# Dilated attention: splitting the two heads' probability transposes between the DMA crossbar and the tensor engine

A Trainium2 kernel in raw Bass, reviewed for correctness before it was run.

## The reference

~~~python
import math
import jax, jax.numpy as jnp
from jax import lax
import numpy as np
D_MODEL = 1024
BATCH = 1
SEQ = 256
DEPTH = 2
N_HEADS = 16
HEAD_DIM = D_MODEL // N_HEADS
N_A_LAYERS = DEPTH // 2
N_B_LAYERS = DEPTH - N_A_LAYERS
Q_BLOCK = 128
DILATED_GROUPS = ((128, 1), (512, 4), (2048, 16))
N_GROUPS = len(DILATED_GROUPS)
NUM_BUCKETS = 32
MAX_DISTANCE = 2048
D_FF = -(-8 * D_MODEL // (3 * 256)) * 256
RMS_EPS = 1e-6
NEG_INF = -1e30
kernel_name = "yoco_stickbreak_dilated_hybrid"
def rms_norm(x, g):
    xf = x.astype(jnp.float32)
    y = xf * lax.rsqrt(jnp.mean(xf * xf, axis=-1, keepdims=True) + RMS_EPS)
    return (y * g.astype(jnp.float32)).astype(x.dtype)
def swiglu(x, w_gate_up, w_down):
    gate, up = jnp.split(x @ w_gate_up, 2, axis=-1)
    return (jax.nn.silu(gate) * up) @ w_down
def stick_breaking_attention(q, k, v):
    b, h, s, dh = q.shape
    nb = s // Q_BLOCK
    scale = dh ** -0.5
    kf = k.astype(jnp.float32)
    vf = v.astype(jnp.float32)
    qb = q.reshape(b, h, nb, Q_BLOCK, dh).transpose(2, 0, 1, 3, 4)
    key_pos = jnp.arange(s)
    def one_block(args):
        q_blk, j = args
        z = jnp.einsum('bhqd,bhkd->bhqk', q_blk.astype(jnp.float32), kf) * scale
        q_pos = j * Q_BLOCK + jnp.arange(Q_BLOCK)
        strict = key_pos[None, :] < q_pos[:, None]
        log_stay = jnp.where(strict, jax.nn.log_sigmoid(-z), 0.0)
        after = jnp.concatenate([log_stay[..., 1:], jnp.zeros_like(log_stay[..., :1])], axis=-1)
        log_a = jax.nn.log_sigmoid(z) + lax.cumsum(after, axis=3, reverse=True)
        a = jnp.where(strict, jnp.exp(log_a), 0.0)
        return jnp.einsum('bhqk,bhkd->bhqd', a, vf)
    out = lax.map(one_block, (qb, jnp.arange(nb)))
    return out.transpose(1, 2, 0, 3, 4).reshape(b, h, s, dh).astype(q.dtype)
def mixer_a(xn, w_qkv, w_o):
    b, s, _ = xn.shape
    qkv = (xn @ w_qkv).reshape(b, s, 3, N_HEADS, HEAD_DIM)
    q = qkv[:, :, 0].transpose(0, 2, 1, 3)
    k = qkv[:, :, 1].transpose(0, 2, 1, 3)
    v = qkv[:, :, 2].transpose(0, 2, 1, 3)
    o = stick_breaking_attention(q, k, v)
    return o.transpose(0, 2, 1, 3).reshape(b, s, D_MODEL) @ w_o
def to_strided_blocks(t, dilation):
    b, s, h, dh = t.shape
    L = s // dilation
    nb = -(-L // Q_BLOCK)
    t = t.reshape(b, L, dilation, h, dh).transpose(0, 2, 3, 1, 4)
    t = jnp.pad(t, ((0, 0), (0, 0), (0, 0), (0, nb * Q_BLOCK - L), (0, 0)))
    return t.reshape(b, dilation, h, nb, Q_BLOCK, dh)
def banded_keys(kb):
    prev = jnp.concatenate([jnp.zeros_like(kb[:, :, :, :1]), kb[:, :, :, :-1]], axis=3)
    return jnp.concatenate([prev, kb], axis=4)
def from_strided_blocks(t, s):
    b, d, h, nb, blk = t.shape[:5]
    rest = t.shape[5:]
    L = s // d
    t = t.reshape((b, d, h, nb * blk) + rest)[:, :, :, :L]
    t = jnp.moveaxis(t, 3, 1)
    return t.reshape((b, s, h) + rest)
def relative_bucket(distance):
    max_exact = NUM_BUCKETS // 2
    n = jnp.maximum(distance, 0)
    large = max_exact + (jnp.log(jnp.maximum(n, 1).astype(jnp.float32) / max_exact)
                         / math.log(MAX_DISTANCE / max_exact)
                         * (NUM_BUCKETS - max_exact)).astype(jnp.int32)
    large = jnp.minimum(large, NUM_BUCKETS - 1)
    return jnp.where(n < max_exact, n, large)
def dilated_group_attention(qb, kk, vv, rel_bias, window, dilation):
    nb = qb.shape[3]
    w_sub = window // dilation
    scale = HEAD_DIM ** -0.5
    i = jnp.arange(Q_BLOCK)[:, None]
    m = jnp.arange(2 * Q_BLOCK)[None, :]
    rel = Q_BLOCK + i - m
    band = (rel >= 0) & (rel <= w_sub)
    blk = jnp.arange(nb)[:, None, None]
    valid = band[None] & (blk * Q_BLOCK - Q_BLOCK + m[None] >= 0)
    bias = rel_bias[relative_bucket(rel * dilation)]
    bias = jnp.transpose(bias, (2, 0, 1))[:, None].astype(jnp.float32)
    s = jnp.einsum('brhnqd,brhnkd->brhnqk', qb.astype(jnp.float32), kk.astype(jnp.float32)) * scale + bias
    s = jnp.where(valid, s, NEG_INF)
    lse = jax.nn.logsumexp(s, axis=-1)
    p = jnp.exp(s - lse[..., None])
    o = jnp.einsum('brhnqk,brhnkd->brhnqd', p, vv.astype(jnp.float32))
    return o, lse
def shared_kv_from(x, g_kv, w_kv):
    b, s, _ = x.shape
    kv = (rms_norm(x, g_kv) @ w_kv).reshape(b, s, N_GROUPS, 2, N_HEADS, HEAD_DIM)
    out = []
    for g, (_, dilation) in enumerate(DILATED_GROUPS):
        out.append(banded_keys(to_strided_blocks(kv[:, :, g, 0], dilation)))
        out.append(banded_keys(to_strided_blocks(kv[:, :, g, 1], dilation)))
    return out
def mixer_b(xn, shared_kv, w_q, w_o, rel_bias):
    b, s, _ = xn.shape
    q = (xn @ w_q).reshape(b, s, N_GROUPS, N_HEADS, HEAD_DIM)
    outs, lses = [], []
    for g, (window, dilation) in enumerate(DILATED_GROUPS):
        qb = to_strided_blocks(q[:, :, g], dilation)
        o, lse = dilated_group_attention(qb, shared_kv[2 * g], shared_kv[2 * g + 1], rel_bias, window, dilation)
        outs.append(from_strided_blocks(o, s))
        lses.append(from_strided_blocks(lse, s))
    o = jnp.stack(outs, axis=0)
    lse = jnp.stack(lses, axis=0)
    wts = jax.nn.softmax(lse, axis=0)
    o = jnp.sum(wts[..., None] * o, axis=0)
    return o.reshape(b, s, D_MODEL).astype(xn.dtype) @ w_o
def setup_inputs(seed: int = 0) -> dict:
    key = jax.random.key(seed)
    ks = jax.random.split(key, 12)
    f32 = jnp.float32
    d = D_MODEL
    x = jax.random.normal(ks[0], (BATCH, SEQ, d), f32)
    norm_gains = 1.0 + 0.1 * jax.random.normal(ks[1], (DEPTH, 4, d), f32)
    w_qkv_a = jax.random.normal(ks[2], (N_A_LAYERS, d, 3 * d), f32) * d ** -0.5
    w_o_a = jax.random.normal(ks[3], (N_A_LAYERS, d, d), f32) * d ** -0.5
    g_kv = 1.0 + 0.1 * jax.random.normal(ks[4], (d,), f32)
    w_kv_b = jax.random.normal(ks[5], (d, N_GROUPS * 2 * d), f32) * d ** -0.5
    w_q_b = jax.random.normal(ks[6], (N_B_LAYERS, d, N_GROUPS * d), f32) * d ** -0.5
    w_o_b = jax.random.normal(ks[7], (N_B_LAYERS, d, d), f32) * d ** -0.5
    rel_bias = 0.5 * jax.random.normal(ks[8], (NUM_BUCKETS, N_HEADS), f32)
    w_gate_up = jax.random.normal(ks[9], (DEPTH, d, 2 * D_FF), f32) * d ** -0.5
    w_down = jax.random.normal(ks[10], (DEPTH, D_FF, d), f32) * D_FF ** -0.5
    return {"x": x, "norm_gains": norm_gains, "w_qkv_a": w_qkv_a, "w_o_a": w_o_a,
            "g_kv": g_kv, "w_kv_b": w_kv_b, "w_q_b": w_q_b, "w_o_b": w_o_b,
            "rel_bias": rel_bias, "w_gate_up": w_gate_up, "w_down": w_down}
def reference(x, norm_gains, w_qkv_a, w_o_a, g_kv, w_kv_b, w_q_b, w_o_b, rel_bias, w_gate_up, w_down):
    shared_kv = None
    for layer in range(DEPTH):
        g = norm_gains[layer]
        h = rms_norm(x, g[0])
        if layer < N_A_LAYERS:
            h = mixer_a(h, w_qkv_a[layer], w_o_a[layer])
        else:
            if layer == N_A_LAYERS:
                shared_kv = shared_kv_from(x, g_kv, w_kv_b)
            j = layer - N_A_LAYERS
            h = mixer_b(h, shared_kv, w_q_b[j], w_o_b[j], rel_bias)
        x = x + rms_norm(h, g[1])
        h = swiglu(rms_norm(x, g[2]), w_gate_up[layer], w_down[layer])
        x = x + rms_norm(h, g[3])
    return x
_drawn_inputs = setup_inputs
def setup_inputs(seed=0):
    import zlib
    import numpy as np
    out = dict(_drawn_inputs(seed))
    spreads = {}
    factors = {}
    for name, (base, spread) in spreads.items():
        noise = np.random.default_rng([zlib.crc32(name.encode()), seed]).standard_normal(out[name].shape)
        drawn = base * np.exp(spread * noise) if base else spread * noise
        out[name] = __import__('jax').numpy.asarray(drawn.astype(out[name].dtype))
    for name, factor in factors.items():
        out[name] = (out[name] * factor).astype(out[name].dtype)
    return out
~~~

## The kernel before

This version passed the check below.

Parts that the change does not touch are left out, as marked.

~~~python
import math
import numpy as np
import concourse.bass as bass
from concourse import mybir
from contextlib import ExitStack
D = 1024
SEQ = 256
P = 128
NT = SEQ // P
KT = D // P
NH = 16
DH = D // NH
PAIRS = NH // 2
FF = 2816
FC = 256
STEPS = FF // FC
GROUPS = ((128, 1), (512, 4), (2048, 16))
NG = len(GROUPS)
R = GROUPS[1][1]
RUN = SEQ // R
BUCKETS = 32
MAX_DISTANCE = 2048
EPS = 1e-6
SCALE = DH ** -0.5
OUTSIDE = -1e30
LOWEST = -3e38
HALF = D // 2
UNIT = 2048
RAW = 3
CUT = 6
WORK = 6912
HR = P // R
OWN = [(NG - 1) * HR * (t + 1) for t in range(NT)]
WB = [P * (t + 1) + OWN[t] for t in range(NT)]
WS = sum(WB)
PB = (0, 2 * P)
TP = 5 * P
# ... lines 38 to 43 left out
UNITS = FB0 + 3 * STEPS
# ... lines 45 to 70 left out
def build(nc, x, norm_gains, w_qkv_a, w_o_a, g_kv, w_kv_b, w_q_b, w_o_b, rel_bias, w_gate_up, w_down,
          square, mask, select, out):
    F32, F32R, BF16, U16 = mybir.dt.float32, mybir.dt.float32r, mybir.dt.bfloat16, mybir.dt.uint16
    ACT, ALU = mybir.ActivationFunctionType, mybir.AluOpType
    ds = bass.ds
# ... lines 76 to 83 left out
    bias_rows = nc.dram_tensor("bias_rows", [NH, 2 * R - 1, 2 * RUN], F32, kind="Internal").ap()
    with ExitStack() as ctx:
        def sb(name, shape, dt=F32):
            return ctx.enter_context(nc.sbuf_tensor(name, shape, dt))
        def sem(name):
            return ctx.enter_context(nc.semaphore(name))
# ... lines 90 to 107 left out
        expo = sb("expo", [P, 1])
        work = sb("work", [P, WORK])
        end = [0]
        def carve(n, at=None):
            end[0] = (end[0] if at is None else at) + n
            assert end[0] <= WORK
            return work[:, end[0] - n:end[0]]
        gain_in = carve(P, 0)
        select_in = carve(R * 2 * RUN)
# ... lines 117 to 119 left out
        WA = 3 * P
# ... lines 121 to 124 left out
        strict = carve(P)
        at = end[0]
        ell, spl, arg, wts = (carve(2 * WA).rearrange("p (h n) -> p h n", h=2) for _ in range(4))
        in_xkv = [xkv[:, n, :, :].rearrange("p k s -> p (k s)") for n in range(2)]
# ... lines 129 to 133 left out
        post = carve(D, 0)
        delta = carve(D)
        squares = carve(D)
        silu = carve(NT * FC).rearrange("p (t n) -> p t n", t=NT)
        hid_flat = carve(NT * FC)
        hid = hid_flat.rearrange("p (t n) -> p t n", t=NT)
        hid_words = hid_flat.bitcast(U16).rearrange("p (t n w) -> p t w n", t=NT, w=2)
        plane_cols = delta[:, 0:NT * FC].bitcast(U16)
        planes = plane_cols.rearrange("p (w t n) -> p t w n", w=2, t=NT)
        turned_planes = delta[:, NT * FC:2 * NT * FC].bitcast(U16)
        joined_flat = squares[:, 0:NT * FC]
        joined_words = joined_flat.bitcast(U16).rearrange("p (n w) -> p w n", w=2)
        joined = joined_flat.rearrange("p (t f n) -> p t f n", t=NT, f=2)
        qb = carve(NG * SEQ, 0).rearrange("p (g n) -> p g n", g=NG)
        kb = carve(NG * SEQ).rearrange("p (g n) -> p g n", g=NG)
        vown = [carve(R * P).rearrange("p (r n) -> p r n", r=R) for _ in range(2)]
        second = carve(NT * P)
        whole = carve(SEQ)
        first = carve(NT * P)
        vb = [v.rearrange("p (t n) -> p t n", t=NT) for v in (first, second)]
        prob = [carve(TP) for _ in range(2)]
        halves_in = carve(TP)
        turned = prob
        turned_first = [v[:, 0:4 * P].rearrange("p (t x) -> p t x", t=NT)[:, :, 0:P] for v in turned]
        turned_own = [work[:, end[0] - (3 - hh) * TP + P:][:, 0:6 * P].rearrange("p (t x) -> p t x", t=NT)[:, :, 0:P]
                      for hh in range(2)]
        bias = [carve(WS) for _ in range(2)]
        band = carve(NT * SEQ).rearrange("p (t s) -> p t s", t=NT)
        early_band, own_band = (v.rearrange("p (t n) -> p t n", t=NT) for v in (halves_in[:, 0:NT * RUN], ones[:, :]))
        low = ob[:, :, :].rearrange("p t n -> p (t n)")
        def column(first):
            return lambda n, t: stat[:, first + NT * n + t:first + NT * n + t + 1]
        x_sq, x_rs, h_sq0, h_sq1, h_rs = (column(8 * c) for c in range(5))
        h_sq = (h_sq0, h_sq1)
        peak, npeak, total, inv = (stat[:, 40 + 4 * c:44 + 4 * c] for c in range(4))
        ps = ctx.enter_context(nc.psum_tensor("ps", [P, 8 * 512], F32))
        def bank(b, lo=0, n=512):
            return ps[:, 512 * b + lo:512 * b + lo + n]
        def two_heads(b, n):
            return bank(b, 0, 2 * n).rearrange("p (h n) -> p h n", h=2)
        def banks(b, m, n):
            return ps[:, 512 * b:512 * (b + m)].rearrange("p (m n) -> p m n", m=m)[:, :, 0:n]
        landed = [sem(f"landed{r}") for r in range(RAW)]
        hi_made, lo_made = sem("hi_made"), sem("lo_made")
        first_in, first_used = [sem(f"first_in{n}") for n in range(3)], sem("first_used")
        xf_act, xf_dve = sem("xf_act"), sem("xf_dve")
        w_used = sem("w_used")
        x_again = sem("x_again")
        x_in = [sem(f"x_in{t}") for t in range(NT)]
        eye_in, ones_in, later_in, strict_in, gain_in_s, bias_in, mask_in_s = (sem(n) for n in (
            "eye_in", "ones_in", "later_in", "strict_in", "gain_in", "bias_in", "mask_in"))
        post_in, band_in, bias_stored, out_stored = (sem(n) for n in (
            "post_in", "band_in", "bias_stored", "out_stored"))
        zeros_made = sem("zeros_made")
        last_mean = sem("last_mean")
        gain_done, gain_made, bias_done, bias_out_made, mask_made, expo_made = (sem(n) for n in (
            "gain_done", "gain_made", "bias_done", "bias_out_made", "mask_made", "expo_made"))
        x_made, delta_made, xsq_made, hsq_made, xrs_made, hrs_made, mean_made = (sem(n) for n in (
            "x_made", "delta_made", "xsq_made", "hsq_made", "xrs_made", "hrs_made", "mean_made"))
        xt_done, xt_hi, xt_made, diag_made, rows_done, rows_made = (sem(n) for n in (
            "xt_done", "xt_hi", "xt_made", "diag_made", "rows_done", "rows_made"))
        acc_done = sem("acc_done")
        ot_hi, ot_made = sem("ot_hi"), sem("ot_made")
        z_done, r_done, pva_done = (sem(n) for n in ("z_done", "r_done", "pva_done"))
        qka_made, va_made, abs_made, exp_made, ell_made = (sem(n) for n in (
            "qka_made", "va_made", "abs_made", "exp_made", "ell_made"))
        spl_made, spl_masked, spl_hi, spl_cut_made, arg_made, stay_made, wts_made, wts_masked = (sem(n) for n in (
            "spl_made", "spl_masked", "spl_hi", "spl_cut_made", "arg_made", "stay_made", "wts_made", "wts_masked"))
        exact_made = sem("exact_made")
        job_done, qkb_made, vb_made, q1_done = (sem(n) for n in ("job_done", "qkb_made", "vb_made", "q1_done"))
        block_done, low_made, low_used = (sem(n) for n in ("block_done", "low_made", "low_used"))
        bias_made, s_done, sum_made, peak_made, prob_made, inv_made, norm_made, pt_done, pt_made, pvb_done = (
            sem(n) for n in ("bias_made", "s_done", "sum_made", "peak_made", "prob_made", "inv_made", "norm_made",
                             "pt_done", "pt_made", "pvb_done"))
        up0_done, silu_made, hid_made, ht_done, ht_hi, ht_made = (sem(n) for n in (
            "up0_done", "silu_made", "hid_made", "ht_done", "ht_hi", "ht_made"))
        halves_parted, halves_turned, turns_begun = (sem(n) for n in ("halves_parted", "halves_turned", "turns_begun"))
        planes_made, planes_turned, planes_joined = (sem(n) for n in (
            "planes_made", "planes_turned", "planes_joined"))
        block = ctx.enter_context(nc.Block())
        def query_a(p):
            return A0 + (3 * p + 1 if p else 0)
        def value_a(h):
            return A0 + (3 * h if h else 2)
        def size(s):
            return KT * P if s < WOA0 else 4 * NG * P if B0 <= s < WOB0 else UNIT
        def parts(s):
            if B0 <= s < WOB0:
                return NG
            first = FA0 if s < B0 else FB0
            n = s - first
            is_down = n >= 2 and (n - 2) % 3 == 2 or n == 3 * STEPS - 1
            return 1 if n < 0 or is_down else 2
        def arrived(s):
            return 16 * sum(parts(u) for u in range(s % RAW, s + 1, RAW))
        def store(queue, t, r, half=None):
            cols = slice(0, D) if half is None else slice(HALF * half, HALF * half + HALF)
            queue.wait_ge(x_made, 6 * NT + 2 * t + (2 if half is None else half + 1))
            queue.dma_start(by_residue(out[0])[r, t][:, cols], xn[HR * r:HR * r + HR, t, cols]).then_inc(out_stored, 16)
        BLOCK_BANK = (0, 1, 2, 3, 2, 3)
# ... lines 234 to 246 left out
        def _(sp):
# ... lines 248 to 267 left out
            def pair_b(p, j):
                for n, c in enumerate((2, 1, 0) if p == 0 else (0, 1, 2)):
                    for half in range(2):
                        k4, cols = slice(4 * half, 4 * half + 4), ds(j * P + p * P, P)
# ... lines 272 to 334 left out
        def _(pool):
# ... lines 336 to 353 left out
            def head_bias(b, h):
# ... lines 355 to 373 left out
                for t in range(NT):
                    to, blocked = part(bias[b], t), part(mask_b, t)
                    distances = band[:, t, ::-1].rearrange("p (c u n) -> p u c n", c=R, u=NT)
                    pool.tensor_tensor(to[0], blocked[0], distances[:, 0:t + 1], ALU.add)
                    distances = own_[:, t:t + 1, ::-1].rearrange("p o (u n) -> p u o n", u=NT)
                    inst = pool.tensor_tensor(to[1], blocked[1], distances[:, 0:t + 1].broadcast_to(
                        [P, t + 1, NG - 1, HR]), ALU.add)
                inst.then_inc(bias_made, 1)
# ... lines 382 to 386 left out
            pool.wait_ge(bias_out_made, 1)
            found = bias_out[0:NH, :].rearrange("p (r n) -> p r n", r=R)
            pool.dma_start(bias_rows[:, R - 1:2 * R - 1, 0:2 * RUN - 1], found[:, :, 1:2 * RUN]).then_inc(bias_stored, 16)
            pool.dma_start(bias_rows[:, 0:R - 1, 0:2 * RUN - 1], found[:, 1:R, 0:2 * RUN - 1]).then_inc(bias_stored, 16)
            pool.wait_ge(bias_stored, 32)
            pool.wait_ge(mask_made, 1)
# ... lines 393 to 413 left out
        def _(act):
# ... lines 415 to 474 left out
                act.activation(ell, ell, ACT.Ln, bias=1.0).then_inc(ell_made, 1)
                if ahead is not None:
                    ahead()
                if a % 2 == 0:
                    act.wait_ge(w_used, j * 6 + value_a(a + 1) + 1)
                    act.wait_ge(*((pva_done, j * 2 + a) if a else (xrs_made, NT)))
                    for t in range(NT):
                        inst = act.activation(va[:, t, :], bank(2, 2 * P * t, 2 * P), ACT.Copy, scale=x_rs(0, t))
                    inst.then_inc(va_made, 1)
                act.wait_ge(spl_masked, j * 2 + a + 1)
                act.activation(spl_cut[0], spl, ACT.Copy).then_inc(spl_hi, 1)
                between[0]()
                act.wait_ge(stay_made, j * 2 + a + 1)
                act.activation(wts, arg, ACT.Exp).then_inc(wts_made, 1)
                between[1]()
            def attend_b(a, j, hh):
                act.wait_ge(peak_made, j * 4 + 2 * a + hh + 1)
                for t in range(NT):
                    c, cols = 2 * hh + t, slice(PB[t], PB[t] + WB[t])
                    inst = act.activation(prob[hh][:, cols], prob[hh][:, cols], ACT.Exp, bias=npeak[:, c:c + 1],
                                          accum_out=total[:, c:c + 1])
                inst.then_inc(prob_made, 1)
            def transposed_b(hh):
                act.wait_ge(pt_done, hh + 1)
                act.activation(turned[hh][:, 0:4 * P], bank(4 + 2 * hh), ACT.Copy)
                act.activation(turned[hh][:, 4 * P:TP], bank(5 + 2 * hh, 0, P), ACT.Copy).then_inc(pt_made, 1)
            def turn_halves(to, parts_):
                act.dma_start_transpose(to.bitcast(U16).rearrange("p (b n) -> p b n", n=P), parts_.bitcast(U16)
                                        ).then_inc(halves_turned, 16)
            def low_b(p, j, n):
                if n % 3 == 2:
                    act.wait_ge(w_used, j * 12 + B0 + 6 * p + 2 * (n // 3) + 2)
                else:
                    act.wait_ge(block_done, j * 8 + 4 * (p - 1) + 2 * (n // 3) + n % 3 + 1)
                if p >= 2 or n or not isinstance(j, int):
                    act.wait_ge(low_used, j * 12 + 6 * (p - 1) + n)
                act.activation(low, bank(BLOCK_BANK[n], SEQ, SEQ), ACT.Copy).then_inc(low_made, 1)
            def value_b(p, j, t):
                if t == 0:
                    act.wait_ge(job_done, j * 2 + 3 + p if p else 1)
                    if p >= 2:
                        act.wait_ge(pvb_done, j * 2 + p - 1)
                else:
                    act.wait_ge(w_used, j * 12 + B0 + 6 * p + 6 if p else B0 + 2)
                if p == 0:
                    act.wait_ge(xrs_made, NT * 2 + t + 1)
                src = bank(t, 0, NG * P).rearrange("p (g n) -> p g n", g=NG)
                act.activation(vb[p % 2][:, t, :], src[:, 0], ACT.Copy, scale=x_rs(2, t))
                for r in range(R):
                    tokens = slice(HR * r, HR * r + HR)
                    for g in range(1, NG):
                        row = HR * (2 * t + g - 1)
                        inst = act.activation(vown[p % 2][row:row + HR, r], src[tokens, g], ACT.Copy,
                                              scale=x_rs(2, t)[tokens])
                inst.then_inc(vb_made, 1)
            def step_b(p, j):
                s = B0 + 6 * p
                jj = j * 2
                late = p == 1 and isinstance(j, int)
                hi(s + 4, jj)
                if not late:
                    hi(s + 5, jj)
                low_b(p, j, 0)
                attend_b(p - 1, j, 0)
                low_b(p, j, 1)
                attend_b(p - 1, j, 1)
                if late:
                    hi(s + 5, jj)
                low_b(p, j, 2)
                hi(s + 6, jj)
                low_b(p, j, 3)
                act.wait_ge(halves_parted, j * 4 + 2 * p)
                act.sem_inc(turns_begun, 1)
                turn_halves(prob[1], halves_in)
                hi(s + 7, jj)
                low_b(p, j, 4)
                act.wait_ge(halves_turned, j * 64 + 32 * p - 16)
                act.sem_inc(turns_begun, 1)
                turn_halves(halves_in, prob[0])
                hi(s + 8, jj)
                low_b(p, j, 5)
                hi(s + 9, jj)
                for t in range(NT):
                    value_b(p, j, t)
            def silu_of(l, s, i, j, t):
                if t == 0:
                    act.wait_ge(up0_done, j * 2 + l * STEPS + i + 1)
                else:
                    act.wait_ge(w_used, j * 6 + s + 2)
                if i >= 1:
                    act.wait_ge(hid_made, j * 4 + 2 * (l * STEPS + i - 1) + t + 1)
                act.activation(silu[:, t, :], bank(4 + t, 0, FC), ACT.Silu, scale=x_rs(2 * l + 1, t)
                               ).then_inc(silu_made, 1)
            def planes_ready(l, i, j):
                act.wait_ge(planes_made, j * 4 + 2 * (l * (STEPS - 1) + i) + 2)
            def turn_planes():
                act.dma_start_transpose(turned_planes.rearrange("p (b n) -> p b n", n=P), plane_cols
                                        ).then_inc(planes_turned, 16)
            def swiglu_step(l, s0, i, j, units):
                s = s0 + 3 * i - 1
                for n, u in enumerate(units):
                    if n < NT and i == 1:
                        silu_of(l, s, i, j, n)
# ... lines 578 to 645 left out
            square_h(1, 1, B0 - 1, [1])
            cut_xkv(0, range(4, 8))
            square_x(1, 0)
            hi(B0 + 4)
            cut_xkv(1)
            value_b(0, 0, 0)
            square_x(1, 1)
            hi(B0 + 5)
            value_b(0, 0, 1)
            cut_xq()
            act.preload_act_table(ACT.Exp)
            for u in range(6, 10):
                hi(B0 + u)
            step_b(1, 0)
            step_b(2, 0)
            with act.Fori(0, 2) as j:
                step_b(3, j)
                step_b(4, j)
            step_b(PAIRS - 1, 0)
            attend_b(PAIRS - 1, 0, 0)
            attend_b(PAIRS - 1, 0, 1)
            hi(FB0)
            transposed_b(0)
            transposed_b(1)
            hi(FB0 + 1)
            boundary(2, WOB0 + 3, 6)
            swiglu(1, FB0, [UNITS - 1])
            silu_of(1, UNITS - 4, STEPS - 1, 0, 1)
            for t in range(NT):
                square_h(3, t, UNITS - 1)
            for half in range(2):
                for r in (1, 2):
                    store(act, NT - 1, r, half)
        @block.vector
        def _(dve):
            def lo(s, j=0):
                dve.wait_ge(hi_made, j * 6 + s + 1)
                n, c = size(s), s % CUT
                dve.tensor_tensor(w_lo[:, c, 0:n], raw[:, s % RAW, 0:n], w_hi[:, c, 0:n].bitcast(F32), ALU.subtract
                                  ).then_inc(lo_made, 1)
            def cut_x(n, t, first_bank, dst, gain, ks=range(KT)):
                for k in ks:
                    if k % 4 == 0:
                        dve.wait_ge(xt_hi, KT * n + k + 4)
                    dve.scalar_tensor_tensor(dst[:, 1, k, P * t:P * t + P], bank(first_bank + k // 4, P * (k % 4), P),
                                             gains[:, KT * gain + k:KT * gain + k + 1],
# ... lines 692 to 747 left out
            def cut_ot(k, src, n):
                hi_, lo_ = (ot[:, h, ds(k, 1), :].rearrange("p o (t r m) -> p (o t) r m", t=NT, r=R) for h in range(2))
                dve.tensor_copy(hi_, src).then_inc(ot_hi, 1)
                dve.wait_ge(ot_hi, n)
                dve.tensor_tensor(lo_, src, hi_.bitcast(F32), ALU.subtract).then_inc(ot_made, 1)
            def outputs_a(a, j):
                dve.wait_ge(pva_done, j * 2 + a + 1)
# ... lines 755 to 820 left out
            def scored(hh, t):
                c = 2 * hh + t
                return dve.tensor_tensor_reduce(
                    out=prob[hh][:, PB[t]:PB[t] + WB[t]], in0=bank(2 + 2 * hh + t, 0, WB[t]),
                    in1=bias[hh][:, WB[0] * t:WB[0] * t + WB[t]],
                    scale=1.0, scalar=LOWEST, op0=ALU.add, op1=ALU.max, accum_out=peak[:, c:c + 1])
            def peaks(a, j):
# ... lines 828 to 831 left out
                for hh in range(2):
                    dve.memset(prob[hh][:, WB[0]:PB[1]], 0.0)
                scored(0, 0)
                scored(1, 0)
                dve.wait_ge(s_done, h + 2)
                dve.memset(npeak[:, 2:4], 0.0)
                scored(0, 1).then_inc(sum_made, 1)
                scored(1, 1).then_inc(sum_made, 1)
                for hh in range(2):
                    cols = slice(2 * hh, 2 * hh + 2)
                    dve.wait_ge(sum_made, h + hh + 1)
                    dve.tensor_scalar(npeak[:, cols], peak[:, cols], -1.0, None, ALU.mult).then_inc(peak_made, 1)
            def normalize(a, j, hh):
                h = j * 4 + 2 * a + hh
                cols = slice(2 * hh, 2 * hh + 2)
                dve.wait_ge(prob_made, h + 1)
                dve.reciprocal(inv[:, cols], total[:, cols]).then_inc(inv_made, 1)
                dve.wait_ge(inv_made, h + 1)
                for t in range(NT):
                    c, part = 2 * hh + t, prob[hh][:, PB[t]:PB[t] + WB[t]]
                    inst = dve.tensor_scalar(part, part, inv[:, c:c + 1], None, ALU.mult)
                inst.then_inc(norm_made, 1)
            def by_half(v):
                return v.bitcast(U16).rearrange("p (w n) -> p w n", w=2)
            def by_word(v):
                return v.bitcast(U16).rearrange("p (n w) -> p w n", w=2)
            def part_halves(a, j):
                for hh, to in enumerate((halves_in, prob[0])):
                    h = j * 4 + 2 * a + hh
                    dve.wait_ge(norm_made, h + 1)
                    if hh:
                        dve.wait_ge(halves_parted, h)
                    dve.tensor_copy(by_half(to), by_word(prob[hh])).then_inc(halves_parted, 1)
            def join_halves(a, j):
                dve.wait_ge(halves_turned, j * 64 + 32 * a + 32)
                for hh, found in enumerate((prob[1], halves_in)):
                    if hh:
                        dve.wait_ge(pt_made, j * 4 + 2 * a + 1)
                    dve.tensor_copy(by_word(turned[hh]), by_half(found)).then_inc(pt_made, 1)
            def outputs_b(a, j):
                dve.wait_ge(pvb_done, j * 2 + a + 1)
                cut_ot(j * 2 + a, bank(7, 0, SEQ).rearrange("p (t r m) -> p t r m", t=NT, r=R), j * 2 + (PAIRS + a + 1))
            def step_b(p, j):
                s, jj = B0 + 6 * p, j * 2
                if p >= 2:
                    outputs_b(p - 2, j)
                peaks(p - 1, j)
                if p == 1:
                    lo(s + 3, jj)
                take_block(p, j, 0)
                lo(s + 4, jj)
                take_block(p, j, 1)
                normalize(p - 1, j, 0)
                normalize(p - 1, j, 1)
                take_block(p, j, 2)
                part_halves(p - 1, j)
                lo(s + 5, jj)
                take_block(p, j, 3)
                lo(s + 6, jj)
                take_block(p, j, 4)
                lo(s + 7, jj)
                take_block(p, j, 5)
                lo(s + 8, jj)
                join_halves(p - 1, j)
                lo(s + 9, jj)
            def gated(l, i, j, t):
                n = l * STEPS + i
                dve.wait_ge(silu_made, j * 4 + 2 * n + t + 1)
                if l and not i:
                    dve.wait_ge(ht_done, l)
                dve.scalar_tensor_tensor(hid[:, t, :], bank(4 + t, FC, FC), x_rs(2 * l + 1, t), silu[:, t, :],
                                         ALU.mult, ALU.mult).then_inc(hid_made, 1)
            def part_planes(l, i, j, t):
                dve.wait_ge(hid_made, j * 4 + 2 * (l * STEPS + i) + t + 1)
                dve.tensor_copy(planes[:, t], hid_words[:, t]).then_inc(planes_made, 1)
            def join_planes(l, i, j):
                d = l * (STEPS - 1) + i
                dve.wait_ge(planes_turned, j * 32 + planes_at(l, i))
                dve.tensor_copy(joined_words, turned_planes.rearrange("p (w n) -> p w n", w=2)).then_inc(planes_joined, 1)
                dve.wait_ge(planes_joined, j * 2 + d + 1)
            def cut_hidden(l, i, j, s0=None):
                n, k = l * STEPS + i, hidden_at(i)
                hi_, lo_ = (ot[:, h, k, :].rearrange("p f (t n) -> p t f n", t=NT) for h in range(2))
                if i < STEPS - 1:
                    join_planes(l, i, j)
                    dve.wait_ge(w_used, j * 6 + s0 + 3 * i + 2)
# ... lines 918 to 1057 left out
        def _(pe):
# ... lines 1059 to 1071 left out
            def transpose_x(n, t, first_bank, halves=range(2)):
                for half in halves:
                    pe.wait_ge(x_made, 2 * (NT * (n - 1) + t) + half + 1)
                    for k in range(4 * half, 4 * half + 4):
                        to = x_block(k, t) if n == 2 else bank(first_bank + half, P * (k % 4), P)
                        inst = pe.transpose(to, xn[:, t, P * k:P * k + P], eye[:, :])
                        if k % 4 == 3 or n == 2 and k % 2:
                            inst.then_inc(xt_done, 1)
# ... lines 1080 to 1140 left out
            def outputs_a(a, j):
                pe.wait_ge(va_made, j + a // 2 + 1)
                if a >= 1:
                    pe.wait_ge(ot_made, j * 2 + a)
                pe.wait_ge(wts_masked, j * 2 + a + 1)
                for hh in range(2):
# ... lines 1147 to 1161 left out
            def out_proj(s0, n0, t, ks, halves=range(2)):
                for k in ks:
                    s = s0 + k // 2
                    pe.wait_ge(lo_made, s + 1)
                    pe.wait_ge(ot_made, n0 + k + 1)
                    w = cut_unit(s, k=2)
                    for half in halves:
# ... lines 1169 to 1191 left out
            def transpose_hidden(l):
# ... lines 1193 to 1198 left out
                inst.then_inc(ht_done, 1)
            def down_part(l, s, i, j, t, parts_):
                pe.wait_ge(lo_made, j * 6 + s + 1)
                pe.wait_ge(ht_made, j * 2 + l * STEPS + i + 1)
                w = cut_unit(s, k=2)
                for f, half in parts_:
                    inst = by_x(bank(2 * t + half),
                                [ot[:, n, hidden_at(i).start + f, P * t:P * t + P] for n in range(2)],
# ... lines 1207 to 1209 left out
            FH = [(f, half) for f in range(2) for half in range(2)]
# ... lines 1211 to 1288 left out
            def scores_b(a, j):
                heads = [slice(DH * hh, DH * hh + DH) for hh in range(2)]
                def every(t):
                    for hh, r in enumerate(heads):
                        mm(bank(2 + 2 * hh + t, 0, P * (t + 1)), qb[r, 0, P * t:P * t + P], kb[r, 0, 0:P * (t + 1)],
                           start=True, stop=True, skip_group_check=True)
                def own(t, g):
                    for run in range(R):
                        to = slice(HR * run, HR * run + HR)
                        tokens = slice(P * t + HR * run, P * t + HR * run + HR)
                        for hh, r in enumerate(heads):
                            out_ = bank(2 + 2 * hh + t, P * (t + 1), OWN[t])[to, :].rearrange(
                                "p (u g n) -> p u g n", u=t + 1, g=NG - 1)
                            keys = kb[r, g, :].rearrange("p (u x) -> p u x", u=NT)
                            inst = mm(out_[:, :, g - 1], qb[r, g, tokens], keys[:, 0:t + 1, to],
                                      start=True, stop=True, skip_group_check=True)
                    return inst
                pe.wait_ge(qkb_made, j * 12 + 6 * a + 3 if a else 2)
                every(0)
                every(1)
                if not a:
                    pe.wait_ge(qkb_made, 3)
                for t in range(NT):
                    own(t, 1)
                    own(t, 2).then_inc(s_done, 1)
            def transpose_b(a, hh):
                pe.wait_ge(norm_made, 2 * a + hh + 1)
                if hh:
                    pe.wait_ge(ot_made, PAIRS + a)
                for n in range(TP // P):
                    inst = pe.transpose(bank(4 + 2 * hh, P * n, P), prob[hh][:, P * n:P * n + P], eye[:, :])
                inst.then_inc(pt_done, 1)
            def outputs_b(a, j):
                pe.wait_ge(vb_made, j * 4 + 2 * a + 2)
                pe.wait_ge(pt_made, j * 4 + 2 * a + 2)
                pe.wait_ge(ot_made, j * 2 + (PAIRS + a))
                tokens = bank(7, 0, SEQ).rearrange("p (t x) -> p t x", t=NT)
                for kt in range(NT):
                    for hh in range(2):
                        dims = slice(DH * hh, DH * hh + DH)
                        mm(tokens[dims, kt:, :], vb[a % 2][:, kt, dims],
                           turned[hh][:, 3 * P:4 * P] if kt else turned_first[hh], start=kt == 0, stop=False,
                           skip_group_check=True)
                for r in range(R):
                    at_ = slice(HR * r, HR * r + HR)
                    for hh in range(2):
                        dims = slice(DH * hh, DH * hh + DH)
                        inst = mm(tokens[dims, :, at_], vown[a % 2][:, r, dims], turned_own[hh][:, :, at_],
                                  start=False, stop=True, skip_group_check=True)
                inst.then_inc(pvb_done, 1)
            def step_b(p, j):
                jj, a, before = j * 2, p - 1, j * 12 + 6 * (p - 1)
                if p >= 2:
                    outputs_b(a - 1, j)
                scores_b(a, j)
                pe.wait_ge(vb_made, j * 4 + 2 * p - 1)
                wide_b(p, jj, 0, 0, 0).then_inc(block_done, 1)
                pe.wait_ge(vb_made, j * 4 + 2 * p)
                wide_b(p, jj, 0, 1, 1).then_inc(block_done, 1)
                pe.wait_ge(sum_made, j * 4 + 2 * a + 1)
                wide_b(p, jj, 0, 2, 2)
                wide_b(p, jj, 1, 0, 3).then_inc(block_done, 1)
                pe.wait_ge(low_used, before + 3)
                wide_b(p, jj, 1, 1, 2).then_inc(block_done, 1)
                pe.wait_ge(low_used, before + 4)
                wide_b(p, jj, 1, 2, 3)
                values_b(p, jj, 0)
                values_b(p, jj, 1)
            def keep_busy(n):
                for _ in range(n):
                    mm(bank(2, 0, SEQ), rows[:, 0:P], rows[:, :], start=True, stop=True)
            pe.wait_ge(zeros_made, 1)
            keep_busy(4)
            pe.wait_ge(eye_in, 16)
            for t in range(NT):
                if t:
                    pe.wait_ge(gain_in_s, 16 * 2)
                    pe.transpose(bank(3, 0, 9 * KT), gain_in[0:9 * KT, :], eye[0:9 * KT, 0:9 * KT]).then_inc(gain_done, 1)
                pe.wait_ge(x_in[t], 16)
                for k in range(KT):
                    inst = pe.transpose(bank(4 + k // 2, SEQ * (k % 2) + P * t, P), xn[:, t, P * k:P * k + P], eye[:, :])
                    if t and k % 2:
                        inst.then_inc(xt_done, 1)
            first_columns(0)
            first_columns(1)
            pe.wait_ge(ones_in, 16)
            spread_rows(1)
# ... lines 1376 to 1419 left out
            values_b(0, 0, 1)
            pe.wait_ge(vb_made, 1)
            columns_b(0, 0, 1, 0, 0, 0)
            columns_b(0, 0, 1, 1, 0, SEQ).then_inc(job_done, 1)
            spread_rows(2)
            pe.wait_ge(vb_made, 2)
            columns_b(0, 0, 1, 2, 1, 0)
            columns_b(0, 0, 0, 0, 1, SEQ).then_inc(job_done, 1)
            pe.wait_ge(qkb_made, 1)
            columns_b(0, 0, 0, 1, 0, 0).then_inc(q1_done, 1)
            pe.wait_ge(qkb_made, 2)
            columns_b(0, 0, 0, 2, 1, 0)
            step_b(1, 0)
            with pe.Fori(0, 3) as j:
                step_b(2, j)
                step_b(3, j)
            outputs_b(PAIRS - 2, 0)
            scores_b(PAIRS - 1, 0)
            pe.wait_ge(vb_made, 2 * PAIRS - 1)
            out_proj(WOB0, PAIRS, 0, range(7), [0])
            pe.wait_ge(vb_made, 2 * PAIRS)
            out_proj(WOB0, PAIRS, 0, range(7), [1])
            transpose_b(PAIRS - 1, 0)
            out_proj(WOB0, PAIRS, 1, [0])
            transpose_b(PAIRS - 1, 1)
            out_proj(WOB0, PAIRS, 1, [1, 2])
            outputs_b(PAIRS - 1, 0)
            out_proj(WOB0, PAIRS, 1, [3])
            out_proj(WOB0, PAIRS, 0, [7])
            out_proj(WOB0, PAIRS, 1, range(4, 7))
            transpose_x(3, 0, 6, [0])
            out_proj(WOB0, PAIRS, 1, [7])
            transpose_x(3, 0, 6, [1])
            swiglu(1, FB0, 2)
NAMES = ["x", "norm_gains", "w_qkv_a", "w_o_a", "g_kv", "w_kv_b", "w_q_b", "w_o_b", "rel_bias", "w_gate_up", "w_down"]
def kernel(**inputs):
    import concourse.bacc as bacc
    from concourse.bass_utils import run_bass_kernel_spmd
    nc = bacc.Bacc("TRN2", target_bir_lowering=False, num_devices=1)
    arrays, args = {}, []
    for name, a in [(n, inputs[n]) for n in NAMES] + list(shape_constants().items()):
        a = np.ascontiguousarray(a)
        arrays[f"in_{name}"] = a
        args.append(nc.dram_tensor(f"in_{name}", a.shape, mybir.dt.from_np(a.dtype), kind="ExternalInput").ap())
    args.append(nc.dram_tensor("out_x", (1, SEQ, D), mybir.dt.float32, kind="ExternalOutput").ap())
    build(nc, *args)
    return run_bass_kernel_spmd(nc, [arrays], core_ids=[0]).results[0]["out_x"]
~~~

## The change

Each pair of heads needs its two probability tiles transposed before the product with the values. Previously both tiles went through the DMA transpose, one after the other, as 16-bit halves. This version sends head 0 by DMA (`halves_in` to `prob[0]`, joined back into `halves_in`) and head 1 through tensor engine transposes into banks 6 and 7, which the scalar engine copies back to `prob[1]`. The two paths overlap, one DMA round trip leaves the critical path, and the last pair still transposes both heads on the tensor engine.

~~~diff
--- before.py
+++ after.py
@@ -152,11 +152,11 @@
         first = carve(NT * P)
         vb = [v.rearrange("p (t n) -> p t n", t=NT) for v in (first, second)]
         prob = [carve(TP) for _ in range(2)]
         halves_in = carve(TP)
-        turned = prob
+        turned = [halves_in, prob[1]]
         turned_first = [v[:, 0:4 * P].rearrange("p (t x) -> p t x", t=NT)[:, :, 0:P] for v in turned]
-        turned_own = [work[:, end[0] - (3 - hh) * TP + P:][:, 0:6 * P].rearrange("p (t x) -> p t x", t=NT)[:, :, 0:P]
+        turned_own = [work[:, end[0] - (1 + hh) * TP + P:][:, 0:6 * P].rearrange("p (t x) -> p t x", t=NT)[:, :, 0:P]
                       for hh in range(2)]
         bias = [carve(WS) for _ in range(2)]
         band = carve(NT * SEQ).rearrange("p (t s) -> p t s", t=NT)
         early_band, own_band = (v.rearrange("p (t n) -> p t n", t=NT) for v in (halves_in[:, 0:NT * RUN], ones[:, :]))
@@ -206,9 +206,9 @@
             sem(n) for n in ("bias_made", "s_done", "sum_made", "peak_made", "prob_made", "inv_made", "norm_made",
                              "pt_done", "pt_made", "pvb_done"))
         up0_done, silu_made, hid_made, ht_done, ht_hi, ht_made = (sem(n) for n in (
             "up0_done", "silu_made", "hid_made", "ht_done", "ht_hi", "ht_made"))
-        halves_parted, halves_turned, turns_begun = (sem(n) for n in ("halves_parted", "halves_turned", "turns_begun"))
+        halves_parted, halves_turned = sem("halves_parted"), sem("halves_turned")
         planes_made, planes_turned, planes_joined = (sem(n) for n in (
             "planes_made", "planes_turned", "planes_joined"))
         block = ctx.enter_context(nc.Block())
         def query_a(p):
@@ -493,14 +493,14 @@
                     c, cols = 2 * hh + t, slice(PB[t], PB[t] + WB[t])
                     inst = act.activation(prob[hh][:, cols], prob[hh][:, cols], ACT.Exp, bias=npeak[:, c:c + 1],
                                           accum_out=total[:, c:c + 1])
                 inst.then_inc(prob_made, 1)
-            def transposed_b(hh):
-                act.wait_ge(pt_done, hh + 1)
+            def transposed_b(a, j, hh):
+                act.wait_ge(pt_done, j * 2 + (a + 1 if hh else PAIRS))
                 act.activation(turned[hh][:, 0:4 * P], bank(4 + 2 * hh), ACT.Copy)
                 act.activation(turned[hh][:, 4 * P:TP], bank(5 + 2 * hh, 0, P), ACT.Copy).then_inc(pt_made, 1)
-            def turn_halves(to, parts_):
-                act.dma_start_transpose(to.bitcast(U16).rearrange("p (b n) -> p b n", n=P), parts_.bitcast(U16)
+            def turn_halves():
+                act.dma_start_transpose(prob[0].bitcast(U16).rearrange("p (b n) -> p b n", n=P), halves_in.bitcast(U16)
                                         ).then_inc(halves_turned, 16)
             def low_b(p, j, n):
                 if n % 3 == 2:
                     act.wait_ge(w_used, j * 12 + B0 + 6 * p + 2 * (n // 3) + 2)
@@ -540,18 +540,15 @@
                 attend_b(p - 1, j, 1)
                 if late:
                     hi(s + 5, jj)
                 low_b(p, j, 2)
+                act.wait_ge(halves_parted, j * 2 + p)
                 hi(s + 6, jj)
+                turn_halves()
                 low_b(p, j, 3)
-                act.wait_ge(halves_parted, j * 4 + 2 * p)
-                act.sem_inc(turns_begun, 1)
-                turn_halves(prob[1], halves_in)
                 hi(s + 7, jj)
                 low_b(p, j, 4)
-                act.wait_ge(halves_turned, j * 64 + 32 * p - 16)
-                act.sem_inc(turns_begun, 1)
-                turn_halves(halves_in, prob[0])
+                transposed_b(p - 1, j, 1)
                 hi(s + 8, jj)
                 low_b(p, j, 5)
                 hi(s + 9, jj)
                 for t in range(NT):
@@ -664,10 +661,10 @@
             step_b(PAIRS - 1, 0)
             attend_b(PAIRS - 1, 0, 0)
             attend_b(PAIRS - 1, 0, 1)
             hi(FB0)
-            transposed_b(0)
-            transposed_b(1)
+            transposed_b(PAIRS - 1, 0, 0)
+            transposed_b(PAIRS - 1, 0, 1)
             hi(FB0 + 1)
             boundary(2, WOB0 + 3, 6)
             swiglu(1, FB0, [UNITS - 1])
             silu_of(1, UNITS - 4, STEPS - 1, 0, 1)
@@ -855,20 +852,13 @@
                 return v.bitcast(U16).rearrange("p (w n) -> p w n", w=2)
             def by_word(v):
                 return v.bitcast(U16).rearrange("p (n w) -> p w n", w=2)
             def part_halves(a, j):
-                for hh, to in enumerate((halves_in, prob[0])):
-                    h = j * 4 + 2 * a + hh
-                    dve.wait_ge(norm_made, h + 1)
-                    if hh:
-                        dve.wait_ge(halves_parted, h)
-                    dve.tensor_copy(by_half(to), by_word(prob[hh])).then_inc(halves_parted, 1)
+                dve.wait_ge(norm_made, j * 4 + 2 * a + 1)
+                dve.tensor_copy(by_half(halves_in), by_word(prob[0])).then_inc(halves_parted, 1)
             def join_halves(a, j):
-                dve.wait_ge(halves_turned, j * 64 + 32 * a + 32)
-                for hh, found in enumerate((prob[1], halves_in)):
-                    if hh:
-                        dve.wait_ge(pt_made, j * 4 + 2 * a + 1)
-                    dve.tensor_copy(by_word(turned[hh]), by_half(found)).then_inc(pt_made, 1)
+                dve.wait_ge(halves_turned, j * 32 + 16 * a + 16)
+                dve.tensor_copy(by_word(turned[0]), by_half(prob[0])).then_inc(pt_made, 1)
             def outputs_b(a, j):
                 dve.wait_ge(pvb_done, j * 2 + a + 1)
                 cut_ot(j * 2 + a, bank(7, 0, SEQ).rearrange("p (t r m) -> p t r m", t=NT, r=R), j * 2 + (PAIRS + a + 1))
             def step_b(p, j):
@@ -877,23 +867,23 @@
                     outputs_b(p - 2, j)
                 peaks(p - 1, j)
                 if p == 1:
                     lo(s + 3, jj)
+                lo(s + 4, jj)
                 take_block(p, j, 0)
-                lo(s + 4, jj)
                 take_block(p, j, 1)
                 normalize(p - 1, j, 0)
+                part_halves(p - 1, j)
                 normalize(p - 1, j, 1)
                 take_block(p, j, 2)
-                part_halves(p - 1, j)
                 lo(s + 5, jj)
                 take_block(p, j, 3)
                 lo(s + 6, jj)
                 take_block(p, j, 4)
                 lo(s + 7, jj)
                 take_block(p, j, 5)
+                join_halves(p - 1, j)
                 lo(s + 8, jj)
-                join_halves(p - 1, j)
                 lo(s + 9, jj)
             def gated(l, i, j, t):
                 n = l * STEPS + i
                 dve.wait_ge(silu_made, j * 4 + 2 * n + t + 1)
@@ -1310,19 +1300,18 @@
                     pe.wait_ge(qkb_made, 3)
                 for t in range(NT):
                     own(t, 1)
                     own(t, 2).then_inc(s_done, 1)
-            def transpose_b(a, hh):
-                pe.wait_ge(norm_made, 2 * a + hh + 1)
+            def transpose_b(a, j, hh):
+                pe.wait_ge(norm_made, j * 4 + 2 * a + hh + 1)
                 if hh:
-                    pe.wait_ge(ot_made, PAIRS + a)
+                    pe.wait_ge(ot_made, j * 2 + (PAIRS + a))
                 for n in range(TP // P):
                     inst = pe.transpose(bank(4 + 2 * hh, P * n, P), prob[hh][:, P * n:P * n + P], eye[:, :])
                 inst.then_inc(pt_done, 1)
             def outputs_b(a, j):
                 pe.wait_ge(vb_made, j * 4 + 2 * a + 2)
                 pe.wait_ge(pt_made, j * 4 + 2 * a + 2)
-                pe.wait_ge(ot_made, j * 2 + (PAIRS + a))
                 tokens = bank(7, 0, SEQ).rearrange("p (t x) -> p t x", t=NT)
                 for kt in range(NT):
                     for hh in range(2):
                         dims = slice(DH * hh, DH * hh + DH)
@@ -1349,8 +1338,9 @@
                 wide_b(p, jj, 0, 2, 2)
                 wide_b(p, jj, 1, 0, 3).then_inc(block_done, 1)
                 pe.wait_ge(low_used, before + 3)
                 wide_b(p, jj, 1, 1, 2).then_inc(block_done, 1)
+                transpose_b(a, j, 1)
                 pe.wait_ge(low_used, before + 4)
                 wide_b(p, jj, 1, 2, 3)
                 values_b(p, jj, 0)
                 values_b(p, jj, 1)
@@ -1438,11 +1428,11 @@
             pe.wait_ge(vb_made, 2 * PAIRS - 1)
             out_proj(WOB0, PAIRS, 0, range(7), [0])
             pe.wait_ge(vb_made, 2 * PAIRS)
             out_proj(WOB0, PAIRS, 0, range(7), [1])
-            transpose_b(PAIRS - 1, 0)
+            transpose_b(PAIRS - 1, 0, 0)
             out_proj(WOB0, PAIRS, 1, [0])
-            transpose_b(PAIRS - 1, 1)
+            transpose_b(PAIRS - 1, 0, 1)
             out_proj(WOB0, PAIRS, 1, [1, 2])
             outputs_b(PAIRS - 1, 0)
             out_proj(WOB0, PAIRS, 1, [3])
             out_proj(WOB0, PAIRS, 0, [7])
~~~

## The check

The check is the build for the chip, then a run in the instruction-level simulator with its race detector on. The run must end, and the outputs must be finite and agree with the reference within bounds. The ways it can end:

A. it passes
B. a data race: two accesses to the same memory (SBUF, PSUM or DRAM) that nothing orders, a PSUM bank conflict among them
C. a semaphore race: a wait that different increments can meet, or an increment or clear that is not ordered with a wait and can change what the wait sees
D. deadlock or hang: instructions wait on each other for ever, whether the build finds the cycle, the simulator stops, or the run times out
E. NaN or inf turns up in an output or on the way
F. wrong values: finite, but they differ from the reference by more than the check allows
G. a read of memory that was never written or still holds another tile's data, or an access out of bounds
H. the build refuses the kernel: no space, an operand or instruction that the hardware rules do not allow, or a check of the builder such as low-precision accumulation
I. the chip stops the program with an error

## The review, before the run

**Layout.** With `TP = 640`, `prob[0]`, `prob[1]` and `halves_in` lie at `end-3TP`, `end-2TP` and `end-TP`. `end[0] - (1 + hh) * TP + P` gives `halves_in+P` for head 0 and `prob[1]+P` for head 1, which agrees with `turned = [halves_in, prob[1]]`. The oversized 6P slice stays inside `work`, because the bias tiles follow. Safe.

**Head 0 path.**
- `normalize(…, 0)` raises `norm_made` to 2a+1, and `part_halves` waits for that value.
- `halves_parted` now rises once per pair. ACT waits `j * 2 + p`, which is the true pair number plus one.
- The DMA writes `prob[0]` only after DVE has read it.
- `join_halves` waits `j * 32 + 16 * a + 16`, one 16 per pair. It writes `halves_in` after the DMA has read it.
- The next `part_halves` overwrites `halves_in` after `outputs_b(p - 2)` waited on `pvb_done`. Safe.

**Head 1 path in the loop.**
- `transpose_b(a, j, 1)` waits `norm_made` at 4j+2a+2. It also waits `ot_made` at `j * 2 + (PAIRS + a)`, so bank 7 has been read by `cut_ot`.
- Dropping the `ot_made` wait from PE `outputs_b` is covered by this earlier wait on the same engine.
- Older readers of bank 6 on ACT and DVE precede `prob_made` and `norm_made`. Safe.

**`pt_made`.** It now rises once from DVE and once from ACT per pair in the loop. The only remaining wait is the full count 2a+2. Neither engine can add for pair a+1 before PE has passed that wait: DVE waits `pvb_done`, and ACT waits `pt_done` from a later transpose. The count is sound. The last pair takes it from 14 to 16.

**Deadlock.** PE reaches the loop transpose after `low_used` +3 (`take_block` 2). DVE has finished both `normalize` calls by then. ACT's `transposed_b` comes after `low_b` 4, whose `block_done` is raised before the transpose. `lo(s + 4)` needs only `hi(s + 4)`, the first item of ACT's step. No cycle found.

**`turns_begun`.** Its definition and both visible increments are gone, and no visible line waits on it. A use in an omitted line would stop the build.

**`pt_done`, the least trusted place.** PE raises it once per `transpose_b` call.
- `step_b(1, 0)` and three trips of `step_b(2, j)`, `step_b(3, j)` make seven calls, all for head 1. The count is 7 after pair 6.
- The epilogue runs `transpose_b(PAIRS - 1, 0, 0)`, giving 8, then `out_proj(WOB0, PAIRS, 1, [0])`, then `transpose_b(PAIRS - 1, 0, 1)`, giving 9.

The ACT wait is `act.wait_ge(pt_done, j * 2 + (a + 1 if hh else PAIRS))`. In the loop, head 1 of pair a waits a+1, which is right. In the epilogue, head 0 waits `PAIRS` = 8, also right. Head 1 waits 7+1 = 8, but its own transposes make the count 9.

So `transposed_b(PAIRS - 1, 0, 1)` can start as soon as head 0's transposes are done. Its wait adds nothing to the one just passed. ACT then reads bank 6 and the first 128 columns of bank 7 while PE may still write them. It also overwrites `turned[1]`, which is `prob[1]`, the tile PE reads as transpose input.

No other line orders the two. ACT's preceding `attend_b` and `hi(FB0)` do not wait on these transposes. The old code waited `hh + 1`, so 2 for head 1, which did cover it.

Stale bank contents would be finite, so without a race detector this would appear as wrong values. The detector should report the unordered ACT and PE accesses first. The Trainium skill's "PSUM — Partial Sum Buffer" page says such engine pairs on one bank and quadrant also collide on hardware.

**Numerics.** A transpose only moves values, and the last pair already used the PE path. The gap columns 192 to 256 are still set to zero.

Chances: A 4%, B 84%, C 4%, D 2%, E 1%, F 2%, G 1%, H 2%, I 0%.

Forecast: B

## The result

The version failed with a data race.

~~~text
PsumBankConflict: PSUM bank conflict (core 0): Activation READ(ps) and the earlier PE WRITE(ps) both use PSUM bank 6, partitions 0-31, and nothing orders them: the earlier instruction is PE instruction #3270 and engine Activation is only synchronized with PE instructions through #3260. Two engines may not access one 2048-byte PSUM bank within the same 32-partition quadrant at the same time, reads included and whether or not their bytes overlap (here partitions 0-127 on PE and 0-127 on Activation): the bank is one single-ported RAM per partition and the hardware does not arbitrate. On trn2 the NEFF runs to completion and NRT reports TRAINIUM_NC_ERROR_TYPE_PSUM_COLLISION (NRT_EXEC_COMPLETED_WITH_ERR, code 1004), a colliding read can return corrupted data and a colliding Activation or DVE write is mostly dropped; measured for every pairing of a PE write, an Activation read or write and a DVE read or write in one block, clean across quadrants and across banks. Order the two with a semaphore wait, or put them on different banks. (neuron-cc's scheduler fences such pairs, in a pass concourse does not run; Tile serializes the accesses to each PSUM bank.)
Prior Instruction I-5561 :  PE Matmult out=[dt.float32@ps_set+3456:[[4096, 128], [1, 128]]] in=[dt.float32@eye_set:[[128, 128], [1, 128]], dt.float32@work_set+4352:[[6912, 128], [1, 128]]] start_tensor_calc=True stop_tensor_calc=True is_transpose=True tile_size=(128, 128) tile_position=(0, 0) 
Current Instruction I-1735 : ACT Activation wait:S[pt_done]>=8 out=[dt.float32@work_set+3968:[[6912, 128], [1, 512]]] in=[dt.float32@ps_set+3072:[[4096, 128], [1, 512]], 0, 1, 0] func=ActivationFunctionType.Copy 
~~~

## The repair

A later version passed the same check. Against the failing version:

~~~diff
--- before.py
+++ after.py
@@ -489,19 +489,19 @@
                 between[1]()
             def attend_b(a, j, hh):
                 act.wait_ge(peak_made, j * 4 + 2 * a + hh + 1)
                 for t in range(NT):
                     c, cols = 2 * hh + t, slice(PB[t], PB[t] + WB[t])
                     inst = act.activation(prob[hh][:, cols], prob[hh][:, cols], ACT.Exp, bias=npeak[:, c:c + 1],
                                           accum_out=total[:, c:c + 1])
                 inst.then_inc(prob_made, 1)
             def transposed_b(a, j, hh):
-                act.wait_ge(pt_done, j * 2 + (a + 1 if hh else PAIRS))
+                act.wait_ge(pt_done, j * 2 + a + (hh if a == PAIRS - 1 else 0) + 1)
                 act.activation(turned[hh][:, 0:4 * P], bank(4 + 2 * hh), ACT.Copy)
                 act.activation(turned[hh][:, 4 * P:TP], bank(5 + 2 * hh, 0, P), ACT.Copy).then_inc(pt_made, 1)
             def turn_halves():
                 act.dma_start_transpose(prob[0].bitcast(U16).rearrange("p (b n) -> p b n", n=P), halves_in.bitcast(U16)
                                         ).then_inc(halves_turned, 16)
             def low_b(p, j, n):
                 if n % 3 == 2:
                     act.wait_ge(w_used, j * 12 + B0 + 6 * p + 2 * (n // 3) + 2)
                 else:
~~~

## Why

The faulty line is the threshold in ACT's `transposed_b`: `act.wait_ge(pt_done, j * 2 + (a + 1 if hh else PAIRS))`.

PE raises `pt_done` once per `transpose_b` call, on the last of its five transposes (`inst.then_inc(pt_done, 1)`). The change puts `transpose_b(a, j, 1)` into PE's `step_b`. That runs once in `step_b(1, 0)` and twice in each of the three trips of `pe.Fori(0, 3)`, so the count is 7 after pair 6.

In the epilogue the last pair calls `transpose_b` for both heads. Head 0 takes the count to 8. PE then issues `out_proj(WOB0, PAIRS, 1, [0])`, and head 1's transposes take the count to 9.

| ACT call | wait | count that covers it |
|---|---|---|
| loop, head 1 of pair a | a + 1 | a + 1 |
| epilogue, head 0 | `PAIRS` = 8 | 8 |
| epilogue, head 1 | 7 + 1 = 8 | 9 |

The formula for head 1 assumes one transpose call per pair. The last pair has two, so its second wait repeats the first and adds no order. The old wait, `hh + 1`, gave 1 and 2. That was right when only the epilogue raised the semaphore.

The message shows this case. The waiting instruction carries `wait:S[pt_done]>=8`, reads `ps_set+3072` (3072 / 512 = bank 6) and writes `work_set+3968`, the start of `turned[1]`, which is `prob[1]`. The PE transpose reads `work_set+4352`, which is 384 = 3 × 128 words further, and writes `ps_set+3456`, column 384 of bank 6. It is therefore n = 3 of head 1, the last of the five that lands in bank 6; n = 4 goes to bank 7. ACT is ordered with PE only through #3260, and this transpose is #3270.

The same missing order leaves at least two more pairs open, which the message does not report. ACT's second copy reads bank 7, which n = 4 writes. ACT's first copy overwrites `prob[1]`, which PE reads as transpose input.

The repair changes this one line: `j * 2 + a + (hh if a == PAIRS - 1 else 0) + 1`. In the loop a is never `PAIRS - 1`, so the wait stays at the pair number plus one. In the epilogue head 0 still waits 8, and head 1 now waits 9.

The ninth increment sits on head 1's last transpose, and PE matmuls complete in program order. Both bank reads and the overwrite of `prob[1]` therefore come after all five transposes. This is a cure, not a way to quiet the checker. The repair has no unrelated lines, and the later version passed the same check.

The evidence does not settle whether the outputs would also have been wrong, because the run stopped at the conflict. Nor does it fix the split of the ten PE instructions after #3260. Four of the positions fit n = 0 to 3, but the body of `out_proj` is partly left out.

## On a chip

Yes, it can do harm. The Trainium skill's "PSUM — Partial Sum Buffer" page says a TensorE write and a ScalarE read in one bank and quadrant at once raise a collision, with the run ending in status 1004 and mostly wrong data for the reader. From the code, ACT released at 8 can also copy bank 6 before head 1's transposes and overwrite `prob[1]` before PE has read it; how often the accesses would really meet was not run.

## The review in hindsight

The review forecast B and named the wait, the call and the bank that the tool reported. The deciding step was counting every `pt_done` increment across both loop structures (7, then 8, then 9) and putting each ACT threshold beside it. That showed the epilogue's head 1 waiting "7+1 = 8, but its own transposes make the count 9". It then checked whether any other line ordered the two engines, and compared the old `hh + 1`.

There is one small gap. It said of ACT's preceding work that "`attend_b` and `hi(FB0)` do not wait on these transposes". The waits of `attend_b` are printed, but the body of `hi` is left out, so that half was assumed. The tool message, which has ACT synchronized only through #3260, bears it out. The remark that stale contents "would be finite" is likewise not shown by any run.

## What to carry to other kernels

When a helper that raises a semaphore moves from an epilogue into a loop, recount the semaphore over the whole kernel and recheck every threshold on it. Treat the last iteration separately if it raises the semaphore a different number of times.

If two successive consumers of different PSUM data on one engine wait for the same value of one semaphore, and nothing clears or lowers it in between, the second wait orders nothing new. Where PE raises that semaphore on its own matmuls or transposes, as `pt_done` here, check that each threshold reaches an increment attached to the last instruction that writes the bank being read, or to a later PE matmul, since PE matmuls complete in program order.
